# A change to a kernel

A Trainium2 kernel in Tile for eight cores. Each change is traced through the code before it is run; then its result is given, and at the end why.

## The inputs

From the reference program:

~~~python
D_MODEL = 2048
BATCH = 1
SEQ = 256
DEPTH = 2
N_MIXERS = 2
N_A_LAYERS = (DEPTH + 1) // 2
N_B_LAYERS = DEPTH // 2
DA_HEAD_DIM = 128
DA_HEADS = D_MODEL // (2 * DA_HEAD_DIM)
SW_HEAD_DIM = 64
SW_HEADS = D_MODEL // SW_HEAD_DIM
SW_KV_HEADS = SW_HEADS // 8
SW_GROUP = SW_HEADS // SW_KV_HEADS
SW_QKV_WIDTH = (SW_HEADS + 2 * SW_KV_HEADS) * SW_HEAD_DIM
WINDOW = 128
Q_BLOCK = 128
D_FF = 4 * D_MODEL
ROPE_THETA = 10000.0
LN_EPS = 1e-5
ALPHA = (2 * DEPTH) ** 0.25
BETA = (8 * DEPTH) ** -0.25
N_MOD = 6
kernel_name = "hybrid_diffattn_swa_sink_deepnorm_adaln"
_drawn_inputs = setup_float32
def setup_float32(seed: int = 0) -> dict:
    key = jax.random.key(0)
    ks = jax.random.split(key, 24)
    f32 = jnp.float32
    def nrm(k, shape, s):
        return jax.random.normal(k, shape, f32) * s
    D = D_MODEL
    return {
        "x": nrm(ks[0], (BATCH, SEQ, D), 1.0),
        "c": nrm(ks[1], (BATCH, D), 1.0),
        "w_ada": nrm(ks[2], (DEPTH, D, N_MOD * D), 0.2 * D ** -0.5),
        "b_ada": nrm(ks[3], (DEPTH, N_MOD * D), 0.02),
        "ln_mix_g": 1.0 + nrm(ks[4], (DEPTH, D), 0.02),
        "ln_mix_b": nrm(ks[5], (DEPTH, D), 0.02),
        "ln_mlp_g": 1.0 + nrm(ks[6], (DEPTH, D), 0.02),
        "ln_mlp_b": nrm(ks[7], (DEPTH, D), 0.02),
        "w_up": nrm(ks[8], (DEPTH, D, D_FF), D ** -0.5),
        "w_down": nrm(ks[9], (DEPTH, D_FF, D), BETA * D_FF ** -0.5),
        "a_w_qkv": nrm(ks[10], (N_A_LAYERS, D, 3 * D), D ** -0.5),
        "a_w_o": nrm(ks[11], (N_A_LAYERS, D, D), BETA * D ** -0.5),
        "a_lambda_q1": nrm(ks[12], (N_A_LAYERS, DA_HEAD_DIM), 0.1),
        "a_lambda_k1": nrm(ks[13], (N_A_LAYERS, DA_HEAD_DIM), 0.1),
        "a_lambda_q2": nrm(ks[14], (N_A_LAYERS, DA_HEAD_DIM), 0.1),
        "a_lambda_k2": nrm(ks[15], (N_A_LAYERS, DA_HEAD_DIM), 0.1),
        "a_subln_g": 1.0 + nrm(ks[16], (N_A_LAYERS, 2 * DA_HEAD_DIM), 0.02),
        "b_w_qkv": nrm(ks[17], (N_B_LAYERS, D, SW_QKV_WIDTH), D ** -0.5),
        "b_b_qkv": nrm(ks[18], (N_B_LAYERS, SW_QKV_WIDTH), 0.02),
        "b_sinks": nrm(ks[19], (N_B_LAYERS, SW_HEADS), 0.5),
        "b_w_o": nrm(ks[20], (N_B_LAYERS, D, D), BETA * D ** -0.5),
        "b_b_o": nrm(ks[21], (N_B_LAYERS, D), 0.02),
    }
def setup_float32(seed=0):
    import zlib
    import numpy as np
    out = dict(_drawn_inputs(seed))
    spreads = {}
    factors = {'a_lambda_q2': 3.091,
     'a_lambda_k2': 3.1,
     'a_subln_g': 22.42,
     'b_b_qkv': 7.227,
     'b_sinks': 8.0,
     'b_b_o': 3.819}
    for name, (base, spread) in spreads.items():
        noise = np.random.default_rng([zlib.crc32(name.encode()), seed]).standard_normal(out[name].shape)
        drawn = base * np.exp(spread * noise) if base else spread * noise
        out[name] = __import__('jax').numpy.asarray(drawn.astype(out[name].dtype))
    for name, factor in factors.items():
        out[name] = (out[name] * factor).astype(out[name].dtype)
    return out
def setup_inputs():
    return {k: jnp.asarray(v).astype(jnp.bfloat16) for k, v in setup_float32(0).items()}
~~~

## The kernel

This version passes the check below. Parts that the changes do not touch are left out, as marked.

~~~python
import math
import numpy as np
import ml_dtypes
from concourse import mybir, bass
F32 = mybir.dt.float32
BF = mybir.dt.bfloat16
ALU = mybir.AluOpType
ACT = mybir.ActivationFunctionType
AX = mybir.AxisListType.X
EPS = 1e-5
ALPHA = 4.0 ** 0.25
D = 2048
NEG = -1e30
GROUPS = [list(range(8))]
E8 = ("core_a", "core_b", "hbm")
def input_shard_spec():
    col3 = (None, None, E8)
    return {
        "w_up": col3,
        "w_down": (None, E8, None),
        "a_w_o": col3,
        "b_w_o": col3,
        "ln_mix_g": (None, E8),
        "ln_mix_b": (None, E8),
        "b_b_o": (None, E8),
        "b_sinks": (None, E8),
    }
def _tables():
    t = np.arange(256, dtype=np.float64)
    def rope(dim):
        inv = 1.0 / (10000.0 ** (np.arange(0, dim, 2, dtype=np.float64) / dim))
        ang = inv[:, None] * t[None, :]
        c, s = np.cos(ang), np.sin(ang)
        return np.concatenate([c, c], 0), np.concatenate([-s, s], 0)
    ca, sa = rope(128)
    cb, sb = rope(64)
    cb, sb = np.tile(cb, (2, 1)), np.tile(sb, (2, 1))
    i = np.arange(128)
# ... lines 39 to 53 left out
    return np.concatenate(
        [ident, perm_a, prev, causal, ca, sa, perm_b, dup, duprot, cb / 8, sb / 8, grp, sel], 1
    ).astype(ml_dtypes.bfloat16)
def kernel(tc, ins, outs):
# ... lines 58 to 61 left out
    NA, NB = 1024, 1920
    NSEM = 40
    SYNC = mybir.DependencyInfo(mybir.DependencyClass.Sync, mybir.DependencyReason.DATA)
    sp = nc.sync.partition_id()
    ap_ = nc.scalar.partition_id()
    with (
# ... lines 68 to 72 left out
        tc.sbuf_pool(name="pay", bufs=1) as payp,
        tc.psum_pool(name="mm", bufs=4) as pm,
        tc.psum_pool(name="ax", bufs=2) as px,
        tc.psum_pool(name="sc", bufs=2) as psc,
        tc.manual_schedule(engines={mybir.EngineType.PE, mybir.EngineType.Pool, mybir.EngineType.DVE, mybir.EngineType.Activation, mybir.EngineType.SP}),
    ):
        crow = cp.tile([16, 128], BF, name="crow")
        nc.scalar.dma_start(out=crow[:], in_=ins["c"][0].rearrange("(k p) -> k p", p=128))
        cst = cp.tile([128, NB], BF, name="cst")
        csu = cp.tile([128, 256], BF, name="csu")
        nc.scalar.dma_start(out=cst[:, 0:128], in_=table[:, 0:128])
        rowa = cp.tile([12, 256], BF, name="rowa")
        nc.scalar.dma_start(out=rowa[:], in_=ins["b_ada"][:, :].rearrange("l (s n) -> (l s) n", s=6)[:, bass.ds(ap_ * 256, 256)])
        nc.scalar.preload_act_table(ACT.Silu)
        xo = cp.tile([128, 2, 256], BF, name="xo")
        nc.sync.dma_start(out=xo[:], in_=x_in[0][:, bass.ds(sp * 256, 256)].rearrange("(h p) d -> p h d", p=128))
        rowb = cp.tile([8, 256], BF, name="rowb")
        rowc = cp.tile([6, 256], BF, name="rowc")
        nc.vector.memset(rowc[:], 0.0)
        row8 = cp.tile([8, 2, 256], BF, name="row8")
        sink = cp.tile([128, 4], BF, name="sink")
        bq = ins["b_b_qkv"][0]
        def small_loads_b():
            for n, nm in enumerate(("a_lambda_q1", "a_lambda_k1", "a_lambda_q2", "a_lambda_k2")):
                nc.gpsimd.dma_start(out=rowb[n // 2:1 + n // 2, 128 * (n % 2):128 * (n % 2) + 128], in_=ins[nm][:, :])
            nc.gpsimd.dma_start(out=rowb[2:3, :], in_=ins["a_subln_g"][:, :])
            for n, nm in enumerate(("ln_mix_g", "ln_mix_b")):
                nc.gpsimd.dma_start(out=rowb[3 + 2 * n:5 + 2 * n, :], in_=ins[nm][:, :])
            nc.gpsimd.dma_start(out=rowb[7:8, :], in_=ins["b_b_o"][:, :])
        def small_loads_c():
            gp = nc.gpsimd.partition_id()
            for n, nm in enumerate(("ln_mlp_g", "ln_mlp_b")):
                nc.gpsimd.dma_start(out=rowc[2 * n:2 + 2 * n, :], in_=ins[nm][:, bass.ds(gp * 256, 256)])
                nc.gpsimd.dma_start(out=row8[:, n, :], in_=ins[nm][1].rearrange("(c n) -> c n", c=8))
            nc.gpsimd.dma_start(out=rowc[4:5, :], in_=bq[bass.ds(gp * 256, 256)].unsqueeze(0))
            nc.gpsimd.dma_start(out=rowc[5:6, 0:64], in_=bq[bass.ds((gp // 2) * 64 + 2048, 64)].unsqueeze(0))
            nc.gpsimd.dma_start(out=rowc[5:6, 64:128], in_=bq[bass.ds((gp // 2) * 64 + 2304, 64)].unsqueeze(0))
            nc.gpsimd.dma_start(out=sink[:], in_=ins["b_sinks"][0].partition_broadcast(128))
        queue = []
        WINDOW = 4
        units = {}
        def throttled(i):
            if len(queue) >= WINDOW:
                tc.add_manual_dep(i.ins, queue[-WINDOW].ins.name, SYNC, reason="throttle")
            queue.append(i)
        W = {}
        def load(srcs, shape, key):
            t = wp.tile([128, 4096], BF, name="wt", tag="w")
            v = t[:].rearrange("p (a b) -> p a b", b=shape)
            part = 1024 // shape
            for a0 in range(4):
                for n, (s, c0, c1) in enumerate(srcs):
                    sl = slice(a0 * part, a0 * part + part)
                    i = nc.sync.dma_start(out=v[:, sl, c0:c1], in_=s[:, sl, :])
                    throttled(i)
                    if n == 0:
                        units[key + (a0,)] = i
            W[key] = v
        def kview(w):
            return w.rearrange("(k p) n -> p k n", p=128)
        def load_ada(l, s):
            v = kview(ins["w_ada"][l])
            load([(v[:, :, bass.ds(sp * 256 + 2048 * s, 256)], 0, 256)], 256, ("ada", l, s))
# ... lines 136 to 139 left out
        def load_mlp_up(l):
            v = kview(ins["w_up"][l])
            for n in range(4):
                load([(v[:, :, 256 * n:256 * n + 256], 0, 256)], 256, ("up", l, n))
        def load_mlp_down(l):
            v = kview(ins["w_down"][l])
            for n in range(4):
                load([(v[:, :, 512 * n:512 * n + 512], 0, 512)], 512, ("dn", l, n))
# ... lines 148 to 182 left out
        warm = cp.tile([128, 4], F32, name="warm")
        nc.vector.memset(warm[:], 0.0)
        ones = cp.tile([128, 128], BF, name="ones")
        nc.vector.memset(ones[:], 1.0)
        onesd = cp.tile([128, 2], BF, name="onesd")
        nc.vector.memset(onesd[:], 1.0 / D)
        epst = cp.tile([128, 1], F32, name="epst")
        nc.vector.memset(epst[:], EPS)
        pc = px.tile([128, 1024], BF, name="pc", tag="ax")
        nc.tensor.transpose(pc[:, 0:16], crow[:], ident[0:16, 0:16])
        cact = cp.tile([128, 16], BF, name="cact")
        nc.scalar.activation(cact[:], pc[:, 0:16], ACT.Silu)
        nc.scalar.preload_act_table_set("natural_log_exp_and_others")
        xT = cp.tile([128, 2, 2, 128], BF, name="xT")
        p = pm.tile([128, 2, 2, 128], BF, name="ptx", tag="mm")
# ... lines 198 to 201 left out
        pt = px.tile([128, 1024], BF, name="pt", tag="ax")
        for j in range(2):
            nc.tensor.transpose(pt[:, 12 * j:12 * j + 12], rowa[:, 128 * j:128 * j + 128], ident[0:12, 0:12])
        cola = cp.tile([128, 2, 12], F32, name="cola")
        nc.vector.tensor_copy(cola[:].rearrange("p a b -> p (a b)"), pt[:, 0:24])
        def ada_b(l, s):
            return cola[:, :, 6 * l + s]
        mod = {}
        def ada(l, s):
            ada_mm(l, s)()
        def ada_mm(l, s, pool=None):
            w = W["ada", l, s]
            p = pool.tile([128, 512], F32, name="pada", tag="mm") if pool else px.tile([128, 512], F32, name="pada", tag="ax")
# ... lines 215 to 217 left out
            def finish():
                m = cp.tile([128, 2], F32, name=f"mod{l}{s}")
                if s in (1, 2, 4, 5):
                    nc.vector.scalar_tensor_tensor(m[:], p[:, 0:2], 1.0, ada_b(l, s), ALU.add, ALU.add)
                else:
                    nc.vector.tensor_tensor(m[:], p[:, 0:2], ada_b(l, s), ALU.add)
                mod[l, s] = m
            return finish
        HOLDS = [
            (("qkv0", 1, 0), ("h", 0, 1)),
            (("up", 0, 0, 0), ("o", 0, 0)),
            (("up", 0, 1, 0), ("o", 0, 1)),
            (("up", 0, 2, 0), ("u", 0, 0)),
            (("up", 0, 3, 0), ("u", 0, 1)),
            (("ada", 1, 0, 2), ("r", 0, 0)),
            (("kv1", 3), ("v", 0, 0)),
            (("ada", 1, 3, 0), ("o", 1, 0)),
            (("up", 1, 1, 0), ("u", 1, 0)),
        ]
        def dest(shape, name, dt=BF):
            return cp.tile(shape, dt, name=name)
        shared = {}
        distinct = []
        for h in range(2):
            bo = dest([128, 8, 256], f"bo{h}")
            wd = 264 if h == 0 else 260
            bu = dest([128, 8, wd], f"bu{h}")
            br = dest([128, 8, 64], f"br{h}")
# ... lines 246 to 258 left out
        with tc.collective(replica_groups=GROUPS, shared_outs=[t[:] for t in distinct], sems=NSEM) as cc:
            sems = list(cc.sems)
            def send(key, src, **kw):
                d = shared[key]
                s = sems.pop()
                cc.remote_dma_broadcast_einops(d, src, remote_sem=s, **kw)
                cc.wait_inc(s, 16, acquire=[d])
            AG = dict(repeat="R p f -> S p R f")
# ... lines 267 to 272 left out
            for h in range(2):
                pay = payp.tile([128, 264], BF, name="payh", tag=f"pay{h}")
# ... lines 275 to 279 left out
            def columns(rows, n, name):
                pt = px.tile([128, 1024], BF, name="pt" + name, tag="ax")
                for j in range(2):
                    nc.tensor.transpose(pt[:, n * j:n * j + n], rows[:, 128 * j:128 * j + 128], ident[0:n, 0:n])
                c = cp.tile([128, 2, n], F32, name="col" + name)
                nc.vector.tensor_copy(c[:].rearrange("p a b -> p (a b)"), pt[:, 0:2 * n])
                return c
# ... lines 287 to 290 left out
            lpf = cp.tile([128, 2], F32, name="lpf")
            onesf = cp.tile([128, 128], F32, name="onesf")
            nc.vector.memset(onesf[:], 1.0)
            nc.vector.tensor_tensor(lpf[:], colb[:, 0, 0:2], colb[:, 1, 0:2], ALU.mult)
            pl = px.tile([128, 512], F32, name="pl", tag="ax")
            nc.tensor.matmul(pl[:, 0:2], onesf[:], lpf[:], start=True, stop=True)
            lex = cp.tile([128, 2], F32, name="lex")
            nc.scalar.activation(lex[:], pl[:, 0:2], ACT.Exp)
            nlam = cp.tile([128, 1], F32, name="nlam")
            nc.vector.tensor_scalar(nlam[:], lex[:, 1:2], lex[:, 0:1], lam_init, ALU.subtract, ALU.subtract)
            gsub = cp.tile([128, 2], F32, name="gsub")
# ... lines 302 to 304 left out
            k0 = cp.tile([128, 2, 256], BF, name="k0")
            scale_a = 128 ** -0.5
            rot0 = {}
            def qkv0(h):
                d = shared["h", 0, h]
                for m in range(2):
                    qs = tp.tile([128, 2, 128], BF, name="qs", tag="qs", bufs=4)
                    p = pm.tile([128, 2, 128], F32, name="pqk", tag="mm")
                    for n in range(2):
                        for k in range(16):
                            nc.tensor.matmul(p[:, n, :], W["qkv0", m][:, k, 128 * n:128 * n + 128], d[:, k // 2, (k % 2) * 128:(k % 2) * 128 + 128], start=(k == 0), stop=(k == 15))
                    nc.scalar.activation(qs[:], p[:], ACT.Copy, scale=scale_a if m == 0 else 1.0)
                    rot0[h, m] = qs
                    yield
                pv = pm.tile([128, 512], F32, name="pv", tag="mm")
                for k in range(16):
                    nc.tensor.matmul(pv[:, 0:256], d[:, k // 2, (k % 2) * 128:(k % 2) * 128 + 128], W["qkv0", 2][:, k, :], start=(k == 0), stop=(k == 15))
                vt = cp.tile([128, 256], BF, name=f"vt{h}")
                nc.scalar.copy(vt[:], pv[:, 0:256])
                vtok[h] = vt
                yield
            def rope0(h, m):
                hs = slice(h * 128, h * 128 + 128)
                qs = rot0[h, m]
                pr = pm.tile([128, 2, 128], F32, name="prot", tag="mm")
                nc.tensor.matmul(pr[:], perm_a, qs[:], start=True, stop=True)
                t1 = tp.tile([128, 2, 128], BF, name="t1", tag=f"t1{m}")
                t2 = tp.tile([128, 2, 128], BF, name="t2", tag=f"t2{m}")
                nc.vector.tensor_tensor(t1[:], qs[:], tCA[:, hs].unsqueeze(1).to_broadcast([128, 2, 128]), ALU.mult)
                nc.vector.tensor_tensor(t2[:], pr[:], tSA[:, hs].unsqueeze(1).to_broadcast([128, 2, 128]), ALU.mult)
                if m == 0:
                    qk[h] = (t1, t2)
                else:
                    nc.vector.tensor_tensor(k0[:, :, hs], t1[:], t2[:], ALU.add)
            def attn0(h):
                nk = h + 1
                ks = slice(0, 128 * nk)
                s = psc.tile([128, 2, 256], F32, name="s", tag="s")
# ... lines 343 to 346 left out
                mx = tp.tile([128, 2], F32, name="mx")
                nc.vector.tensor_reduce(mx[:], s[:, 0:2, ks], AX, ALU.max, negate=True)
                e = tp.tile([128, 2, 256], BF, name="e", tag="e")
                sm = tp.tile([128, 2], F32, name="sm")
# ... lines 351 to 353 left out
                rc = tp.tile([128, 3], F32, name="rc")
                nc.vector.reciprocal(rc[:, 0:2], sm[:])
                nc.vector.tensor_scalar(rc[:, 2:3], rc[:, 1:2], nlam[:], None, ALU.mult)
                a = tp.tile([128, 256], BF, name="a")
                nc.vector.tensor_scalar(a[:, ks], e[:, 0, ks], rc[:, 0:1], None, ALU.mult)
                nc.vector.scalar_tensor_tensor(a[:, ks], e[:, 1, ks], rc[:, 2:3], a[:, ks], ALU.mult, ALU.add)
                pt_ = px.tile([128, 1024], BF, name="pat", tag="ax")
                for b in range(nk):
                    nc.tensor.transpose(pt_[:, b * 128:b * 128 + 128], a[:, b * 128:b * 128 + 128], ident)
                aT = tp.tile([128, 256], BF, name="aT")
                nc.vector.tensor_copy(aT[:, ks], pt_[:, ks])
                yield
                po = pm.tile([128, 512], F32, name="po", tag="mm")
                for b in range(nk):
                    nc.tensor.matmul(po[:, 0:256], aT[:, b * 128:b * 128 + 128], vtok[b][:], start=(b == 0), stop=(b == nk - 1))
                sq = tp.tile([128, 256], BF, name="sq")
                rs = tp.tile([128, 1], F32, name="rs")
# ... lines 371 to 373 left out
                on = tp.tile([128, 256], BF, name="on")
                nc.scalar.activation(on[:], po[:, 0:256], ACT.Copy, scale=rs[:])
                yield
                pt_ = px.tile([128, 1024], BF, name="pot", tag="ax")
                o = tp.tile([128, 2, 128], BF, name="o")
# ... lines 379 to 383 left out
                yield
            spare = []
            def heat(n):
                if not spare:
                    spare.append(psc.tile([128, 2, 256], F32, name="s", tag="s"))
                for _ in range(n):
                    nc.tensor.matmul(spare[0][:].rearrange("p a b -> p (a b)"), ident, cst[:, 512:1024], start=True, stop=True)
            k1 = cp.tile([128, 2, 256], BF, name="k1")
            nc.gpsimd.memset(k1[:], 0.0)
            ck = cp.tile([128, 256], BF, name="ck")
            sk = cp.tile([128, 256], BF, name="sk")
            ab_q = cp.tile([128, 3, 2], F32, name="abq")
            def tables1():
                for t, src in ((ck, tCB), (sk, tSB)):
                    nc.vector.tensor_scalar(t[:], src, 8.0, None, ALU.mult)
            def qkv1(h):
                hs = slice(h * 128, h * 128 + 128)
                wd = 130 if h == 0 else 128
                d = shared["v", 0, h][:, :, 0:2 * wd].rearrange("p r (j t) -> p r j t", j=2)
                q1[h] = [None, None]
                def project(n):
                    p = pm.tile([128, 130], F32, name="pq1", tag="mm")
                    w = W["q1",] if n < 2 else W["kv1",]
                    c0 = 128 * n if n < 2 else 0
                    for k in range(16):
                        nc.tensor.matmul(p[:, 0:wd], w[:, k, c0:c0 + 128], d[:, k // 2, k % 2, 0:wd], start=(k == 0), stop=(k == 15))
                    return p
                def centre(n, p):
                    if h == 0:
                        nc.vector.tensor_tensor(ab_q[:, n, :], p[:, 128:130], abq_bias[:, n, :], ALU.add)
                    t = tp.tile([128, 128], F32, name=f"tq{n}", tag=("tup", "rup", "tq")[n])
                    nc.vector.scalar_tensor_tensor(t[:], st["v", 0, h][:, 0:128], ab_q[:, n, 0:1], p[:, 0:128], ALU.mult, ALU.subtract)
                    return t
                def normalize(n, t):
                    nc.vector.tensor_tensor(t[:], t[:], st["v", 0, h][:, 128:256], ALU.mult)
                    qs = tp.tile([128, 128], BF, name=f"qs1{n}")
                    nc.scalar.activation(qs[:], t[:], ACT.Identity, bias=ab_q[:, n, 1:2], scale=-1.0)
                    return qs
                def rope_q(n, qs):
                    pr = px.tile([128, 128], F32, name="prq", tag="ax")
                    nc.tensor.matmul(pr[:], perm_b, qs[:], start=True, stop=True)
                    t1 = tp.tile([128, 128], BF, name="t11", tag=f"t1{n}")
                    t2 = tp.tile([128, 128], BF, name="t21", tag=f"t2{n}")
                    nc.vector.tensor_tensor(t1[:], qs[:], tCB[:, hs], ALU.mult)
                    nc.vector.tensor_tensor(t2[:], pr[:], tSB[:, hs], ALU.mult)
                    q1[h][n] = (t1, t2)
                def rope_k(kv):
                    pr = px.tile([128, 2, 128], F32, name="prk", tag="ax")
                    nc.tensor.matmul(pr[:, 0, :], dup, kv[:], start=True, stop=True)
                    nc.tensor.matmul(pr[:, 1, :], duprot, kv[:], start=True, stop=True)
                    t3 = tp.tile([128, 128], BF, name="t31")
                    t4 = tp.tile([128, 128], BF, name="t41")
                    nc.vector.tensor_tensor(t3[:], pr[:, 0, :], ck[:, hs], ALU.mult)
                    nc.vector.tensor_tensor(t4[:], pr[:, 1, :], sk[:, hs], ALU.mult)
                    return t3, t4
                def add_k(t3, t4):
                    for n in range(2):
                        rows = slice(64 * n, 64 * n + 64)
                        nc.vector.tensor_tensor(k1[rows, n, hs], t3[rows], t4[rows], ALU.add)
                p2 = project(2)
                yield
                if h == 0:
# ... lines 446 to 457 left out
                    yield
                else:
                    p0 = project(0)
                    yield
# ... lines 462 to 473 left out
                pvt = px.tile([128, 1024], BF, name="pvt", tag="ax")
                nc.tensor.transpose(pvt[:, 0:128], kv[:], ident)
                yield
                v1[h] = cp.tile([128, 64], BF, name=f"vd{h}")
                nc.scalar.copy(v1[h][:], pvt[:, 64:128])
                yield
            def attn1(h):
# ... lines 481 to 483 left out
                def scores(m):
                    s = spare.pop() if spare else psc.tile([128, 2, 256], F32, name="s", tag="s")
                    nm = tp.tile([128, 2], F32, name=f"nm{m}")
                    e = tp.tile([128, 2, 256], BF, name=f"e1{m}", tag=f"e{m}")
                    sm = tp.tile([128, 2], F32, name=f"sm{m}")
                    es = tp.tile([128, 2], F32, name=f"es{m}")
                    c = slice(2 * m, 2 * m + 2)
                    for n in range(2):
                        for i in range(2):
                            nc.tensor.matmul(s[:, n, ks], q1[h][m][i][:], k1[:, n, ks], start=(i == 0), stop=False)
                        nc.tensor.matmul(s[:, n, ks], ident, wmask if h else causal, start=False, stop=True)
                    nc.vector.tensor_reduce(nm[:], s[:, :, ks], AX, ALU.max, negate=True)
                    nc.vector.tensor_tensor(nm[:], nm[:], nsink[:, c], ALU.min)
# ... lines 497 to 501 left out
                def scaled_probs(m):
                    e, sm, es = pairs[m]
                    nc.vector.tensor_tensor(sm[:], sm[:], es[:], ALU.add)
                    nc.vector.reciprocal(sm[:], sm[:])
                    nc.vector.tensor_scalar(e[:, 0, ks], e[:, 0, ks], sm[:, 0:1], None, ALU.mult)
                    if m == 0 or h == 1:
                        nc.vector.tensor_scalar(e[:, 1, ks], e[:, 1, ks], sm[:, 1:2], None, ALU.mult)
                    else:
                        nc.scalar.activation(e[:, 1, ks], e[:, 1, ks], ACT.Copy, scale=sm[:, 1:2])
                def transposed(m):
                    e, sm, es = pairs[m]
                    pt_ = px.tile([128, 2, 2, 128], BF, name="pat1", tag="ax")
                    for n in range(2):
                        for b in range(nk):
                            nc.tensor.transpose(pt_[:, b, n, :], e[:, n, b * 128:b * 128 + 128], ident)
                    pTs[m] = tp.tile([128, 2, 2, 128], BF, name=f"pT{m}")
                    nc.scalar.copy(pTs[m][:, 0:nk], pt_[:, 0:nk])
                scores(0)
                yield
                if h == 0:
# ... lines 522 to 528 left out
                    yield
                else:
                    scores(1)
                    yield
# ... lines 533 to 536 left out
                o = tp.tile([128, 2, 128], BF, name="o")
                for m in range(2):
                    if h:
                        po = psc.tile([128, 2, 256], F32, name="s", tag="s")[:, 0, 0:128]
                    else:
                        po = pm.tile([128, 128], F32, name="po1", tag="mm")[:]
                    for n in range(2):
                        for b in range(nk):
                            nc.tensor.matmul(po[64 * n:64 * n + 64], v1[b][:], pTs[m][:, b, n, :], start=(b == 0), stop=(b == nk - 1))
                    ev["o", 1, h] = nc.scalar.copy(o[:, m, :], po)
                send(("o", 1, h), o[:].rearrange("p a b -> p (a b)"), **AG)
                yield
            def small(shape, name):
                return cp.tile(shape, F32, name=name)
            aff = {}
            def affine(kind, l, g, b, gate, ml, s_sc, s_sh):
                ab = cp.tile([128, 2, 2], BF, name=f"ab{kind}{l}")
                nc.vector.tensor_tensor(ab[:, :, 0], g, mod[ml, s_sc][:], ALU.mult)
                af = small([128, 2], f"af{kind}{l}")
                nc.vector.tensor_copy(af[:], ab[:, :, 0])
                aff[kind, l] = (ab, af, gate)
                def shift():
                    t = small([128, 2], f"abt{kind}{l}")
                    nc.vector.tensor_tensor(t[:], b, mod[ml, s_sc][:], ALU.mult)
                    nc.vector.tensor_tensor(ab[:, :, 1], t[:], mod[ml, s_sh][:], ALU.add)
                if (ml, s_sh) in mod:
                    shift()
                return shift
            def push(kind, l, h, y):
                ab, af, gate = aff[kind, l]
                wd = 130 if h == 0 else 128
                whole = payp.tile([128, 264], BF, name="pay", tag=f"pay{h}")[:, 0:2 * wd + 4]
                pay = whole[:, 0:2 * wd].rearrange("p (a b) -> p a b", a=2)
                zt = zp.tile([128, 2, 128], BF, name="z")
                zz = tp.tile([128, 2, 128], BF, name="zz")
                for j in range(2):
                    nc.vector.scalar_tensor_tensor(zt[:, j, :], y[:, j, 0:128], gate[:, j:j + 1], res[kind, l, h][:, j, :], ALU.mult, ALU.add)
                nc.scalar.activation(zz[:], zt[:], ACT.Square)
                for j in range(2):
                    nc.scalar.activation(pay[:, j, 0:128], zt[:, j, :], ACT.Copy, scale=af[:, j:j + 1])
                z[kind, l, h] = zt
                yield
                if h == 0:
                    nc.vector.tensor_copy(pay[:, :, 128:130], ab[:])
                ps = px.tile([128, 512], F32, name="pst", tag="ax")
                for q, src in ((0, zt), (1, zz)):
                    for j in range(2):
                        nc.tensor.matmul(ps[:, q:q + 1], src[:, j, :], onesd[:, 0:1], start=(j == 0), stop=(j == 1))
                hi = whole[:, 2 * wd:2 * wd + 2]
                nc.vector.tensor_copy(hi, ps[:, 0:2])
                ev[kind, l, h] = nc.vector.tensor_tensor(whole[:, 2 * wd + 2:2 * wd + 4], ps[:, 0:2], hi, ALU.subtract)
                send((kind, l, h), whole, **AG)
                yield
            def rstd_of(mean, name):
                nv = tp.tile([128, 1], F32, name="nv" + name)
                nc.vector.tensor_scalar(nv[:], mean[:, 0:1], mean[:, 0:1], mean[:, 1:2], ALU.mult, ALU.subtract)
                rs = tp.tile([128, 1], F32, name="rs" + name)
                nc.scalar.activation(rs[:], nv[:], ACT.Ln, bias=epst[:], scale=-1.0)
                nc.scalar.activation(rs[:], rs[:], ACT.Exp, scale=-0.5)
                return rs
            def stats(kind, l, h):
                d = shared["s" + kind, l, h]
                ss = tp.tile([128, 2], F32, name="ss")
                nc.vector.tensor_reduce(ss[:], d.rearrange("p r (a f) -> p f r a", a=2), mybir.AxisListType.XY, ALU.add)
                rs = rstd_of(ss, "t")
                dg = tp.tile([128, 3, 128], BF, name="dg")
                nc.vector.tensor_scalar(dg[:, 0, :], ident, ss[:, 0:1], None, ALU.mult)
                yield
                nc.vector.tensor_scalar(dg[:, 1, :], ident, rs[:], None, ALU.mult)
                nc.vector.scalar_tensor_tensor(dg[:, 2, :], ident, rs[:], dg[:, 1, :], ALU.mult, ALU.subtract)
                yield
                ps = px.tile([128, 512], F32, name="pst2", tag="ax")
                nc.tensor.matmul(ps[:, 0:256], ones[:], dg[:, 0:2, :], start=True, stop=False)
                nc.tensor.matmul(ps[:, 128:256], ones[:], dg[:, 2, :], start=False, stop=True)
                t = zp.tile([128, 256], F32, name="st")
                nc.scalar.copy(t[:], ps[:, 0:256])
                st[kind, l, h] = t
                yield
            def residual(kind, l, h, nkey, ga, ba):
                s_ = st[kind, l, h]
                t = tp.tile([128, 2, 128], F32, name="rt", tag="rt")
                r = rp.tile([128, 2, 128], F32, name="res", tag="res")
                nc.vector.tensor_tensor(t[:], z[kind, l, h][:], s_[:, 0:128].unsqueeze(1).to_broadcast([128, 2, 128]), ALU.subtract)
                nc.vector.tensor_tensor(t[:], t[:], s_[:, 128:256].unsqueeze(1).to_broadcast([128, 2, 128]), ALU.mult)
                for j in range(2):
                    nc.scalar.activation(r[:, j, :], t[:, j, :], ACT.Identity, bias=ba[:, j:j + 1], scale=ga[:, j:j + 1])
                res[nkey + (h,)] = r
            def scaled(tag, src, m, add=None):
                r = small([128, 2], f"scl{tag}")
                if add is None:
                    nc.vector.tensor_scalar(r[:], src, m, None, ALU.mult)
                else:
                    nc.vector.scalar_tensor_tensor(r[:], src, m, add, ALU.mult, ALU.add)
                return r
            def wo(l, h):
                d = shared["o", l, h].rearrange("p r (j t) -> p r j t", j=2)
                p = pm.tile([128, 2, 256], F32, name="pwo", tag="mm")
                for j in range(2):
                    for k in range(16):
                        nc.tensor.matmul(p[:, j, 0:128], W["wo", l][:, k, j * 128:j * 128 + 128], d[:, k // 2, k % 2, :], start=(k == 0), stop=(k == 15))
                    yield
                yield from push("u", l, h, p)
            def up(l, h, lag=1, flush=(), split=(), halves=()):
                wd = 130 if h == 0 else 128
                d = shared["u", l, h][:, :, 0:2 * wd].rearrange("p r (j t) -> p r j t", j=2)
                if h == 0:
                    hid[l] = cp.tile([128, 8, 256], BF, name="hid")
                    ab_up[l] = small([128, 8, 2], f"abup{l}")
                s_, done = None, 0
                def finish(n, t):
                    nc.vector.tensor_tensor(t[:], t[:], s_[:, 128:256], ALU.mult)
                    r = tp.tile([128, 128], F32, name="rup")
                    nc.scalar.activation(r[:], t[:], ACT.Relu, bias=ab_up[l][:, n, 1:2], scale=-1.0)
                    nc.scalar.activation(hid[l][:, n, h * 128:h * 128 + 128], r[:], ACT.Square)
                ps, ts = {}, {}
                def evac(n):
                    if h == 0:
                        nc.vector.tensor_copy(ab_up[l][:, n, :], ps[n][:, 128:130])
                    if n:
                        finish(n - 1, ts[n - 1])
                    ts[n] = tp.tile([128, 128], F32, name="tup")
                    nc.vector.scalar_tensor_tensor(ts[n][:], s_[:, 0:128], ab_up[l][:, n, 0:1], ps[n][:, 0:128], ALU.mult, ALU.subtract)
                    if n == 7:
                        finish(7, ts[7])
                for n in range(8):
                    w = W["up", l, n // 2]
                    c0 = (n % 2) * 128
                    ps[n] = p = pm.tile([128, 512], F32, name="pup", tag="mm")
                    for k in range(16):
                        nc.tensor.matmul(p[:, 0:wd], w[:, k, c0:c0 + 128], d[:, k // 2, k % 2, 0:wd], start=(k == 0), stop=(k == 15))
                        if k == 7 and n in halves:
                            yield
                    if n in split:
                        yield
                    if n >= lag:
                        s_ = st["u", l, h]
                        todo = n + 1 if n == 7 or n in flush else n
                        for m in range(done, todo):
                            evac(m)
                        done = todo
                    yield
            def down0(h):
                src = cp.tile([128, 8, 256], BF, name=f"dsrc{h}")
                for g in range(4):
                    w = W["dn", 0, g]
                    for f in range(4):
                        if f % 2 == 0:
                            p = pm.tile([128, 2, 128], F32, name="pdn", tag="mm")
                        for k in range(8):
                            nc.tensor.matmul(p[:, f % 2, :], w[:, k, f * 128:f * 128 + 128], hid[0][:, k, h * 128:h * 128 + 128], start=(k == 0), stop=(k == 7))
                        if f % 2:
                            dst = src[:, 2 * g + f // 2, :]
                            s_ = p[:].rearrange("p a b -> p (a b)")
                            if f // 2:
                                ev["r", 0, h] = nc.vector.tensor_copy(dst, s_)
                            else:
                                nc.scalar.copy(dst, s_)
                            if (g, f) == (3, 3):
                                send(("r", 0, h), src[:], **A2A)
                            yield
            def fold0(h):
                d = shared["r", 0, h]
                p = pm.tile([128, 2, 128], F32, name="pfold", tag="mm")
                for r in range(8):
                    nc.tensor.matmul(p[:].rearrange("p a b -> p (a b)"), ident, d[:, r, :], start=(r == 0), stop=(r == 7))
                yield
                yield from push("v", 0, h, p)
            def resend(h):
                r = res["t", 1, h]
                src = cp.tile([128, 8, 2, 2, 16], BF, name=f"rsrc{h}")
                for j in range(2):
                    v = r[:, j, :].rearrange("p (s t) -> p s t", s=8)
                    nc.vector.tensor_copy(src[:, :, 0, j, :], v)
                    nc.vector.tensor_tensor(src[:, :, 1, j, :], v, src[:, :, 0, j, :], ALU.subtract)
                send(("res", 1, h), src[:].rearrange("p s a j t -> p s (a j t)"), **A2A)
            def down1(h):
                whole = cp.tile([128, 2, 8, 16, 8], BF, name=f"dsrc{h}")
                order = [(c, half) for c in range(8) for half in range(2)]
                if h:
                    steps = ((0, 0), (0, 1), (2, 0), (4, 0), (6, 0), (2, 1), (4, 1), (6, 1))
                    order = [(c + i, half) for c, half in steps for i in range(2)]
                ps = {}
                def evac(q):
                    c, half = order[q]
                    dst = whole[:, half, :, :, c]
                    s_ = ps[q].rearrange("p (s t) -> p s t", s=8)
                    gt = xgate[:, c, half:half + 1]
                    if q % 2:
                        ev["last"] = nc.vector.tensor_scalar(dst, s_, gt, None, ALU.mult)
                    else:
                        nc.scalar.activation(dst, s_, ACT.Copy, scale=gt)
                    if c == 7:
                        send(("r", 2, h, half), whole[:, half].rearrange("p s t c -> p s (t c)"), **A2A)
                for q in range(16):
                    c, half = order[q]
                    n = 2 * c + half
                    w = W["dn", 1, n // 4]
                    f = n % 4
                    ps[q] = p = pm.tile([128, 128], F32, name="pdl", tag="mm")[:]
                    for k in range(8):
                        nc.tensor.matmul(p, w[:, k, f * 128:f * 128 + 128], hid[1][:, k, h * 128:h * 128 + 128], start=(k == 0), stop=(k == 7))
                    if q % 2 == 0:
                        continue
                    evac(q - 1)
                    evac(q)
                    yield
            grow = cp.tile([128, 2, 256], F32, name="grow")
            def rows1():
                pr = pm.tile([128, 512], F32, name="prow", tag="mm")
                nc.tensor.matmul(pr[:], sel8, row8[:].rearrange("p a b -> p (a b)"), start=True, stop=True)
                nc.scalar.copy(grow[:].rearrange("p a b -> p (a b)"), pr[:])
                nc.vector.tensor_copy(grpf[:], csu[:, 0:128])
            sel8 = csu[0:8, 128:256]
            grpf = small([128, 128], "grpf")
            def tail(h):
                dr = shared["res", 1, h].rearrange("p c (a j t) -> p a j t c", a=2, j=2)
                rst = tp.tile([128, 2, 2, 128], BF, name="rst")
                nc.vector.tensor_copy(rst[:].rearrange("p a j (t c) -> p (a j) t c", c=8), dr.rearrange("p a j t c -> p (a j) t c"))
                yield
                ps, sums = [], []
                for j in range(2):
                    d = shared["r", 2, h, j]
                    p = psc.tile([128, 2, 256], F32, name="s", tag="s")[:, 0, 0:128]
                    for a in range(2):
                        nc.tensor.matmul(p, rst[:, a, j, :], ident, start=(a == 0), stop=False)
                    for r in range(8):
                        nc.tensor.matmul(p, d[:, r, :], ident, start=False, stop=(r == 7))
                    sp_ = tp.tile([128, 2], F32, name=f"sfp{j}")
                    junk = tp.tile([128, 128], BF, name="junk")
                    nc.scalar.activation(junk[:], p, ACT.Square, accum_out=sp_[:, 1:2])
                    nc.vector.tensor_reduce(sp_[:, 0:1], p, AX, ALU.add)
                    ps.append(p)
                    sums.append(sp_)
                    yield
                pg = px.tile([128, 512], F32, name="pg", tag="ax")
                for j in range(2):
                    nc.tensor.matmul(pg[:, 0:2], grpf[:], sums[j][:], start=(j == 0), stop=(j == 1))
                mean = tp.tile([128, 2], F32, name="meanf")
                nc.vector.tensor_copy(mean[:], pg[:, 0:2])
                t = [tp.tile([128, 128], F32, name=f"tf{j}") for j in range(2)]
                def scale(j):
                    nc.vector.scalar_tensor_tensor(t[j][:], ps[j], mean[:, 0:1], grow[:, 0, 128 * j:128 * j + 128], ALU.subtract, ALU.mult)
                rs = rstd_of(mean, "f")
                scale(0)
                scale(1)
                fo = tp.tile([128, 256], BF, name="fo")
                for j in range(2):
                    nc.vector.scalar_tensor_tensor(fo[:, 128 * j:128 * j + 128], t[j][:], rs[:], grow[:, 1, 128 * j:128 * j + 128], ALU.mult, ALU.add)
                for g in range(2):
                    send(("f", 1, h, g), fo[64 * g:64 * g + 64], **AG)
                dst = out[0][h * 128:h * 128 + 128, :].flatten().rearrange("(r p n) -> p r n", r=8, n=256)
                for g in range(2):
                    i = nc.sync.dma_start(out=dst[64 * g:64 * g + 64], in_=shared["f", 1, h, g])
                    if h == 0:
                        tc.add_manual_dep(i.ins, ev["last"].ins.name, SYNC, reason="hold")
                yield
            def go(g, n=99):
                for _ in range(n):
                    if next(g, g) is g:
                        break
            qa, qb, aa, ab_ = qkv0(0), qkv0(1), attn0(0), attn0(1)
            go(qa, 1)
            go(qb, 1)
            go(qa, 1)
            rope0(0, 0)
            rope0(0, 1)
            go(qb, 1)
            go(qa)
            go(aa, 1)
            rope0(1, 0)
            go(qb)
            go(aa, 1)
            rope0(1, 1)
            go(aa, 1)
            go(ab_, 1)
            go(aa)
            ada(0, 2)
            go(ab_, 1)
            go(ab_, 1)
            for h in range(2):
                res["u", 0, h] = rp.tile([128, 2, 128], F32, name="res", tag="res")
                nc.vector.tensor_scalar(res["u", 0, h][:], xT[:, h], ALPHA, None, ALU.mult)
            ada(0, 4)
            go(ab_)
            ada(0, 3)
            affine("u", 0, mix_g[0], mix_b[0], mod[0, 2], 0, 4, 3)
            wa, wb = wo(0, 0), wo(0, 1)
            go(wa, 3)
            go(wa)
            go(wb)
            colc = columns(rowc, 6, "c")
            mlp_g, mlp_b = [[colc[:, :, 2 * n + l] for l in range(2)] for n in range(2)]
            abq_bias = cp.tile([128, 3, 2], F32, name="abqb")
            nc.vector.memset(abq_bias[:], 0.0)
            nc.vector.tensor_copy(abq_bias[:, 0:2, 1], colc[:, :, 4])
            nc.vector.tensor_copy(abq_bias[:, 2:3, 1], colc[:, 0:1, 5])
            nsink = cp.tile([128, 4], F32, name="nsink")
            nc.vector.tensor_scalar(nsink[:], sink[:], -1.0, None, ALU.mult)
            sinkf = cp.tile([128, 4], F32, name="sinkf")
            nc.vector.tensor_copy(sinkf[:], sink[:])
            ga0 = scaled("a", mix_g[0], ALPHA)
            ba0 = scaled("b", mix_b[0], ALPHA)
            ua, ub = up(0, 0), up(0, 1)
            sa, sb = stats("u", 0, 0), stats("u", 0, 1)
            go(ua, 1)
            go(sa)
            go(ua, 5)
            go(sb, 2)
            go(ua)
            go(ub, 1)
            go(sb)
            go(ub, 2)
            residual("u", 0, 0, ("v", 0), ga0, ba0)
            go(ub, 3)
            da, db = down0(0), down0(1)
            go(da, 4)
            go(ub)
            tables1()
            go(da)
            ada(0, 5)
            go(db, 2)
            ada(1, 1)
            shift0 = affine("v", 0, mlp_g[0], mlp_b[0], mod[0, 5], 1, 1, 0)
            fa, fb = fold0(0), fold0(1)
            go(fa, 2)
            ada(1, 0)
            shift0()
            go(fa)
            go(db, 1)
            residual("u", 0, 1, ("v", 0), ga0, ba0)
            go(db, 2)
            qa, qb = qkv1(0), qkv1(1)
            aa, ab_ = attn1(0), attn1(1)
            sa, sb = stats("v", 0, 0), stats("v", 0, 1)
            go(sa, 2)
            go(qa, 1)
            go(db, 1)
            go(sa)
            go(qa, 1)
            go(db)
            go(qa, 1)
            go(qa, 2)
            mod12 = ada_mm(1, 2, pm)
            go(qa, 1)
            go(qa, 1)
            go(aa, 1)
            go(fb, 1)
            go(qa, 1)
            go(fb, 1)
            go(aa, 1)
            mod12()
            heat(2)
            go(fb)
            heat(6)
            go(qa)
            go(aa, 1)
            heat(1)
            go(aa, 1)
            go(aa)
            wa, wb = wo(1, 0), wo(1, 1)
            heat(2)
            go(qb, 1)
            go(sb, 1)
            go(sb, 1)
            ga1 = scaled("a1", mlp_g[0], ALPHA)
            gb = small([128, 2], "gbo")
            nc.vector.tensor_tensor(gb[:], mod[1, 2][:], bo_col, ALU.mult)
            ba1 = scaled("b1", mlp_b[0], ALPHA, gb[:])
            go(qb, 1)
            go(sb)
            residual("v", 0, 0, ("u", 1), ga1, ba1)
            go(qb, 1)
            mod14 = ada_mm(1, 4, pm)
            go(qb, 1)
            go(qb, 1)
            mod14()
            shift1 = affine("u", 1, mix_g[1], mix_b[1], mod[1, 2], 1, 4, 3)
            go(wa, 1)
            go(qb, 1)
            go(wa, 1)
            go(wa, 1)
            go(ab_, 1)
            mod13 = ada_mm(1, 3, pm)
            mod13()
            shift1()
            go(wa)
            go(ab_, 1)
            go(qb)
            heat(4)
            go(ab_, 1)
            heat(2)
            go(ab_, 1)
            residual("v", 0, 1, ("u", 1), ga1, ba1)
            ga2 = scaled("a2", mix_g[1], ALPHA)
            ba2 = scaled("b2", mix_b[1], ALPHA)
            ua, ub = up(1, 0), up(1, 1)
            sa, sb = stats("u", 1, 0), stats("u", 1, 1)
            go(ua, 1)
            go(ab_)
            go(sa)
            go(ua, 2)
            go(wb, 3)
            go(ua, 1)
            go(wb)
            go(ua, 3)
            go(sb, 2)
            go(ua)
            go(ub, 1)
            go(sb)
            go(ub, 1)
            residual("u", 1, 0, ("t", 1), ga2, ba2)
            go(ub, 1)
            resend(0)
            go(ub, 1)
            mod15 = ada_mm(1, 5)
            go(ub, 2)
            mod15()
            send("gate", mod[1, 5][:], **AG)
            go(ub)
            rows1()
            residual("u", 1, 1, ("t", 1), ga2, ba2)
            resend(1)
            da, db = down1(0), down1(1)
            ta, tb = tail(0), tail(1)
            go(da, 2)
            go(db, 1)
            go(da, 2)
            go(db, 1)
            go(da, 2)
            go(db, 1)
            go(ta, 1)
            go(da)
            go(tb, 1)
            go(db, 3)
            go(ta, 1)
            go(db, 1)
            go(ta, 1)
            go(db, 1)
            go(ta, 1)
            go(tb, 1)
            spare.clear()
            heat(3)
            go(ta)
            go(tb)
            for unit, event in HOLDS:
                tc.add_manual_dep(units[unit].ins, ev[event].ins.name, SYNC, reason="hold")
~~~

## The check

Each version is built for the chip and then run in the instruction-level simulator with its race detector on. The run must end, and the outputs must be finite and agree with the reference within bounds. A version can fail by a data race, a semaphore race, a deadlock, NaN or inf, wrong values, a read of memory that it has not written, or a refusal by the build. The simulator fills memory that was never written with NaN and refuses most reads of bytes that still belong to an earlier tile. Tile gives a tile its slot at its first write; tiles of one tag take their slots in the order in which the code first writes them, while other ready work may be reordered; a deadlock over slots is found when the kernel is built.

## Change 1, to the kernel above

~~~diff
--- before.py
+++ after.py
@@ -744,7 +744,7 @@
             def rows1():
                 pr = pm.tile([128, 512], F32, name="prow", tag="mm")
                 nc.tensor.matmul(pr[:], sel8, row8[:].rearrange("p a b -> p (a b)"), start=True, stop=True)
-                nc.scalar.copy(grow[:].rearrange("p a b -> p (a b)"), pr[:])
+                nc.vector.tensor_copy(grow[:].rearrange("p a b -> p (a b)"), pr[:])
                 nc.vector.tensor_copy(grpf[:], csu[:, 0:128])
             sel8 = csu[0:8, 128:256]
             grpf = small([128, 128], "grpf")
@@ -756,7 +756,10 @@
                 ps, sums = [], []
                 for j in range(2):
                     d = shared["r", 2, h, j]
-                    p = psc.tile([128, 2, 256], F32, name="s", tag="s")[:, 0, 0:128]
+                    if h:
+                        p = pm.tile([128, 128], F32, name="pfl", tag="mm")[:]
+                    else:
+                        p = psc.tile([128, 2, 256], F32, name="s", tag="s")[:, 0, 0:128]
                     for a in range(2):
                         nc.tensor.matmul(p, rst[:, a, j, :], ident, start=(a == 0), stop=False)
                     for r in range(8):
@@ -926,14 +929,16 @@
             go(ab_, 1)
             heat(2)
             go(ab_, 1)
+            ua, ub = up(1, 0), up(1, 1)
+            sa, sb = stats("u", 1, 0), stats("u", 1, 1)
+            go(ua, 1)
+            go(sa, 1)
+            go(ab_)
+            rows1()
+            go(sa)
             residual("v", 0, 1, ("u", 1), ga1, ba1)
             ga2 = scaled("a2", mix_g[1], ALPHA)
             ba2 = scaled("b2", mix_b[1], ALPHA)
-            ua, ub = up(1, 0), up(1, 1)
-            sa, sb = stats("u", 1, 0), stats("u", 1, 1)
-            go(ua, 1)
-            go(ab_)
-            go(sa)
             go(ua, 2)
             go(wb, 3)
             go(ua, 1)
@@ -953,30 +958,28 @@
             mod15()
             send("gate", mod[1, 5][:], **AG)
             go(ub)
-            rows1()
-            residual("u", 1, 1, ("t", 1), ga2, ba2)
-            resend(1)
             da, db = down1(0), down1(1)
             ta, tb = tail(0), tail(1)
             go(da, 2)
+            residual("u", 1, 1, ("t", 1), ga2, ba2)
+            go(db, 1)
+            go(da, 1)
+            resend(1)
+            go(da, 1)
             go(db, 1)
             go(da, 2)
+            go(ta, 1)
             go(db, 1)
-            go(da, 2)
-            go(db, 1)
-            go(ta, 1)
             go(da)
             go(tb, 1)
-            go(db, 3)
+            go(db, 4)
             go(ta, 1)
-            go(db, 1)
-            go(ta, 1)
-            go(db, 1)
+            go(db)
             go(ta, 1)
             go(tb, 1)
-            spare.clear()
-            heat(3)
             go(ta)
+            spare[:] = [pm.tile([128, 2, 256], F32, name="heat", tag="mm")]
+            heat(2)
             go(tb)
             for unit, event in HOLDS:
                 tc.add_manual_dep(units[unit].ins, ev[event].ins.name, SYNC, reason="hold")
~~~

### Trace

1. Hunks in order.
   - `rows1`: the `grow` evacuation moves from ScalarE to VectorE.
   - `tail`: for h=1, `p` becomes a `pm` tile "pfl" (tag "mm", 4 slots) instead of a `psc` tile (tag "s", 2 slots).
   - Layer-1 up section: `up`, `stats`, `go(ua, 1)`, `go(sa, 1)`, `go(ab_)`, `rows1()` and `go(sa)` now precede `residual("v", 0, 1, ...)`.
   - End section: `residual("u", 1, 1, ...)` and `resend(1)` move in among the `da`/`db` steps, tail steps are re-spaced, and heat uses a `pm` tile.

2. `rows1` operands. `pr` is [128, 512] F32, 2048 bytes, one bank. VectorE may read PSUM, and `grow` is an F32 SBUF tile of 512 elements per partition. Both copies are legal on VectorE. `grow` and `grpf` have one writer each and are read only in `tail`, which still comes later.

3. Are the inputs of `rows1` written before its earlier place? `row8` is filled in `small_loads_c`, in the same loop as `rowc[0:4]` and before `rowc[4:5]`. `columns(rowc, 6, "c")` already consumes `rowc` before layer 0's up, so that function was traced earlier, and Tile waits on the `row8` loads. `sel8` and `grpf` are bound before any call. The load of `csu` is in the lines left out. If it were traced late, or queued behind weights that need slots freed by later matmuls, the earlier read would matter. The printed lines do not show this.

4. "mm" slots at `rows1`. `go(ua, 1)` runs n=0 of `up(1, 0)`. With lag=1 there is no evacuation, so `pup0` is held. `wa` is finished and its `pwo` is read in push; `wb` has not begun; `qb` is finished. `prow` is therefore a second live tile of 4, and VectorE reads it without needing anything later. Then `go(ua, 2)` writes n=1 and n=2 and evacuates tiles 0 and 1, at most three live. No cycle.

5. Does `stats("u", 1, 0)` before `residual("v", 0, 1)` run out of `zp` slots? "st" tiles are written in the order u00, u01, v00, v01, u10, u11. In the passing order `go(sb)` writes u01 and `go(ub, 2)` reads it on VectorE before `residual("u", 0, 0)` reads u00, so at least two slots must exist for VectorE and ScalarE to progress in order.
   - At u10, v00 has had its last read in `residual("v", 0, 0)`, and v01 is still needed. Live: v01 and u10, two.
   - At u11 (`go(sb)` later), v01 has been read by the moved residual. Live: u10 and u11, two.
   
   "z" behaves alike: z of u10 was written in `go(wa)` before the residual in both versions, and z of u11 comes in `go(wb)` after it. The line `go(sb)`, still after the residual, closes this.

6. "res" tiles: `residual("v", 0, 1)` makes `res["u", 1, 1]`, read by push inside `go(wb, 3)`/`go(wb)`. `ga1`, `ba1` exist earlier, and the residual still precedes `go(wb, 3)`. The creation order of "res" tiles is unchanged: u10, u11, t10, t11.

7. Could `go(sa, 1)` ahead of `go(ab_)` make cores wait on each other? `stats` reads `shared["su", 1, 0]`, filled by sends in push u,1,0, which each core issued in `go(wa)`, earlier. `go(ua, 1)` waits for the same payload on TensorE in front of `go(ab_)` in the old order too. The awaited sends depend on nothing in the last part of `ab_`. No loop.

8. End section counted. `down1` yields 8 times.
   - `da`: 2+1+1+2 = 6, then `go(da)` takes the last two.
   - `db`: 1+1+1+4 = 7, then `go(db)` takes the eighth.
   
   Each step allocates two `pdl` tiles and evacuates both, so "mm" never holds more than a few. `go(ta, 1)` builds `rst` from `shared["res", 1, 0]` (sent in `resend(0)`). `go(tb, 1)` reads `shared["res", 1, 1]`, sent by `resend(1)` after the third `da` step, which comes before. `residual("u", 1, 1)` precedes `resend(1)`.

9. `tail` has four yields: `rst`, j=0, j=1, final. New order: ta `rst`, tb `rst`, ta j=0, end of `db`, ta j=1, tb j=0, ta final, heat, tb j=1 and final. For h=0 the two "s" tiles fill both `psc` slots. The earlier occupants, `attn1` tiles and the old spare, have their last accesses before this. Does tb j=0, now ahead of ta's final, need an "s" slot that only ta's `scale` releases? It does not: `p = pm.tile([128, 128], F32, name="pfl", tag="mm")[:]`. All `pdl` tiles are evacuated by then, so "mm" holds pfl0, heat, pfl1: three of four.

10. `tp` tiles across that overlap: tb's `sfp0` is first written while ta's `sfp0` awaits `pg`. The old order already has two `rst` tiles in use across `go(db, 3)`, whose VectorE evacuations would wait with one slot, so the pool's default depth is likely at least two. Even with one, ta's `pg` on TensorE follows tb's j=0 matmuls, which need no `sfp`, so the ScalarE write would be released.

11. `ev["last"]` is read in ta's final as a dependency. `go(db)` completed before, with q=15 odd, so it names the last VectorE evacuation. It lies earlier than ta's output DMA and waits on nothing from it.

12. Remote buffers. The aliasing of `shared` is in the lines left out. Sends are reordered only by `resend(1)` moving later; sem pops keep one per send and are identical on every core. r,2,h still follows receipt of u,1,h from every peer, each sent after that peer's `wo` reads of o,1,h. f,1,h still follows receipt of r,2,h from every peer, sent after the peer's up reads, and `stats("u", 1, h)` is traced before. No ordering chain is shortened by the printed lines.

13. Heat: the [128, 2, 256] F32 tile is 2048 bytes, one bank, with rhs `cst[:, 512:1024]`, 512 columns. It is never read and is released after its second matmul. `spare` is replaced, so no stale tile is touched. "pfl" is its own bank, with `start=(a == 0)` on the first matmul of ten. The Trainium skill's PSUM page states that such a start clears only that bank's bits, so ta's groups in other banks are untouched.

14. Weighing: slots, order and operands close. The riskiest access is the earlier `csu`/`row8` read in `rows1`: `row8` is closed by the `columns(rowc, 6, "c")` read, `csu` only by an unprinted load. Next is tb's overlapping accumulator, closed by the `pm.tile` line. The forecast is a pass.

Verdict before the run: it passes the check (chance of passing: 83 in 100).

### Result

The version passed the check.

## Why change 1 passed

A near version deadlocked:

~~~text
concourse.bass_interp.DeadlockException: Deadlock detected!
Tile s_3334 (needed by I-3335, InstMatmult from kernel.py::761) is waiting for a slot of tag 's' (without tag= or offset=, a tile's tag is its name) of pool 'sc' (bufs=2); all of that tag's slots are held by s_3282, s_3319.
If the tiles on a line above must be live at the same time, raise bufs= for their tag or give some of them another tag.
Core 0, ins I-3336, InstMatmult from kernel.py::761 deadlocked waiting for instruction I-3335, InstMatmult from kernel.py::761 to start in instruction I-3336
[cut]
~~~

From that version to this one:

~~~diff
--- before.py
+++ after.py
@@ -757,5 +757,8 @@
                 for j in range(2):
                     d = shared["r", 2, h, j]
-                    p = psc.tile([128, 2, 256], F32, name="s", tag="s")[:, 0, 0:128]
+                    if h:
+                        p = pm.tile([128, 128], F32, name="pfl", tag="mm")[:]
+                    else:
+                        p = psc.tile([128, 2, 256], F32, name="s", tag="s")[:, 0, 0:128]
                     for a in range(2):
                         nc.tensor.matmul(p, rst[:, a, j, :], ident, start=(a == 0), stop=False)
@@ -976,5 +979,5 @@
             go(tb, 1)
             go(ta)
-            spare.clear()
+            spare[:] = [pm.tile([128, 2, 256], F32, name="heat", tag="mm")]
             heat(2)
             go(tb)
~~~

The easiest place to break is the new end order, where `go(tb, 1)` traces tail 1's first accumulator before `go(ta)` traces the end of tail 0. By then tail 0 has filled both slots of tag "s" (`bufs=2`). Its `scale(0)` and `scale(1)` still have to read those accumulators, and they need `mean`, which comes from the `pg` matmuls. Those matmuls stand behind tail 1's accumulation on TensorE.

The near version took `psc.tile(... tag="s")` for h=1 too. The message shows the loop: `s_3334`, needed by matmul I-3335, waits for tag 's', held by `s_3282` and `s_3319`, likely tail 0's j=0 and j=1 tiles. I-3336 waits behind I-3335, so the later `pg` could not start and neither slot could be freed. The rule comes from the message and the code: a third "s" tile cannot get a slot while both are held by readers placed after it.

Here `if h: p = pm.tile([128, 128], F32, name="pfl", tag="mm")[:]` moves that accumulator to tag "mm" (`bufs=4`). `go(db)` has already evacuated the last `pdl` tiles, so pfl0, heat and pfl1 need at most three slots. Heat also leaves tag "s", through `spare[:] = [pm.tile(...)]`.

On a chip. No chip run of this version is shown, and a pass in the simulator leaves that open.

The trace in hindsight. The forecast was right, decided by step 9, which asks the near version's exact question and closes it with the "pfl" line.

Step 5: "z of u10 was written in `go(wa)`" is false: the third `go(wa, 1)` writes it. "z of u11 comes in `go(wb)`" is false: `go(wb, 3)` writes it. Both stay on the stated sides of the residual.

Step 12: "Sends are reordered only by `resend(1)`" is false: no send changes its place in the sequence. `resend(1)` still follows "gate" and precedes `down1`'s first send, in `da`'s eighth step.

Step 3 on `csu` and step 12 on aliasing rested on left-out lines. The pass settles both for the simulator.

To carry over. When interleaved work starts a second accumulation before the first one's last readers are traced, count the live tiles per PSUM tag, and check whether the matmuls that those readers need stand behind the new tile's matmuls on TensorE.
